# One shared transpose of the input rows for the normalised activations and the residual, with projection weights, norm scales and early PSUM banks rearranged to match

A Trainium2 kernel in raw Bass, reviewed for correctness before it was run.

## The reference

~~~python
import jax, jax.numpy as jnp
from jax import lax
import numpy as np
D_MODEL = 1024
BATCH = 1
SEQ = 256
DEPTH = 1
DEC_BATCH = 8
DEC_SEQ = 1
PAST_LEN = 1024
PAGE_SIZE = 128
POOL_WINDOWS = (2, 4, 8, 16)
N_POOL_GROUPS = len(POOL_WINDOWS)
POOL_GROUP_DIM = D_MODEL // 8
D_POOL = N_POOL_GROUPS * POOL_GROUP_DIM
POOL_STATE_LEN = max(POOL_WINDOWS) - 1
HEAD_DIM = 64
N_HEADS = D_MODEL // 128
D_ATT = N_HEADS * HEAD_DIM
Q_BLOCK = 128
FORGET_BIAS_INIT = 3.0
N_BRANCHES = 2
D_IN = D_POOL + 3 * D_ATT + N_HEADS + N_BRANCHES * D_MODEL
N_EXPERT_GROUPS = 4
EXPERTS_PER_GROUP = 8
N_EXPERTS = N_EXPERT_GROUPS * EXPERTS_PER_GROUP
TOP_K_IN_GROUP = 2
D_EXPERT = D_MODEL // 2
RMS_EPS = 1e-6
kernel_name = 'hybrid_pool_fox_hmoe_step'
def rmsnorm(x, g):
    xf = x.astype(jnp.float32)
    y = xf * lax.rsqrt(jnp.mean(xf * xf, axis=-1, keepdims=True) + RMS_EPS)
    return (y * g.astype(jnp.float32)).astype(x.dtype)
def split_projection(h, w_in, b_forget):
    z = h @ w_in
    o1 = D_POOL
    o2 = o1 + D_ATT
    o3 = o2 + D_ATT
    o4 = o3 + D_ATT
    o5 = o4 + N_HEADS
    u, q, k, v, f_logit, g_logit = jnp.split(z, [o1, o2, o3, o4, o5], axis=-1)
    head_shape = z.shape[:-1] + (N_HEADS, HEAD_DIM)
    logf = jax.nn.log_sigmoid((f_logit + b_forget).astype(jnp.float32))
    gates = g_logit.reshape(z.shape[:-1] + (N_BRANCHES, D_MODEL))
    return u, q.reshape(head_shape), k.reshape(head_shape), v.reshape(head_shape), logf, gates
def pool_mixer(u, prefix, start_pos, w_pool, pool_scale):
    B, T, _ = u.shape
    P = POOL_STATE_LEN
    ext = jnp.concatenate([prefix.astype(u.dtype), u], axis=1)
    cs = jnp.cumsum(ext.astype(jnp.float32), axis=1)
    cs = jnp.pad(cs, ((0, 0), (1, 0), (0, 0)))
    pos = start_pos + jnp.arange(T)
    uf = u.astype(jnp.float32)
    outs = []
    for g, w in enumerate(POOL_WINDOWS):
        lo, hi = g * POOL_GROUP_DIM, (g + 1) * POOL_GROUP_DIM
        win_sum = cs[:, P + 1:P + 1 + T, lo:hi] - cs[:, P + 1 - w:P + 1 - w + T, lo:hi]
        count = jnp.minimum(pos + 1, w).astype(jnp.float32)
        outs.append(win_sum / count[None, :, None] - uf[..., lo:hi])
    pooled = jnp.stack(outs, axis=2)
    mixed = jnp.einsum('btgc,gcd->btgd', pooled, w_pool.astype(jnp.float32)).reshape(B, T, D_POOL)
    mixed = mixed * pool_scale.astype(jnp.float32)
    return mixed.astype(u.dtype), ext[:, -P:]
def fox_block(q, c_q, q_pos, k, v, c_k, k_pos):
    s = jnp.einsum('bqhd,bkhd->bhqk', q.astype(jnp.float32), k.astype(jnp.float32)) * (HEAD_DIM ** -0.5)
    bias = jnp.transpose(c_q, (0, 2, 1))[:, :, :, None] - jnp.transpose(c_k, (0, 2, 1))[:, :, None, :]
    mask = k_pos[None, :] <= q_pos[:, None]
    s = jnp.where(mask[None, None], s + bias, -jnp.inf)
    p = jax.nn.softmax(s, axis=-1)
    return jnp.einsum('bhqk,bkhd->bqhd', p, v.astype(jnp.float32)).astype(v.dtype)
def fox_prompt(q, k, v, logf):
    B, T, H, Dh = q.shape
    c = jnp.cumsum(logf, axis=1)
    pos = jnp.arange(T)
    nb = T // Q_BLOCK
    qb = q.reshape(B, nb, Q_BLOCK, H, Dh).swapaxes(0, 1)
    cb = c.reshape(B, nb, Q_BLOCK, H).swapaxes(0, 1)
    pb = pos.reshape(nb, Q_BLOCK)
    out = lax.map(lambda a: fox_block(a[0], a[1], a[2], k, v, c, pos), (qb, cb, pb))
    return out.swapaxes(0, 1).reshape(B, T, H, Dh)
def fox_sample(q, k, v, logf, cache_k, cache_v, cache_logf, page_table):
    DB, T, H, Dh = q.shape
    past = page_table.shape[1] * PAGE_SIZE
    k_past = cache_k[page_table].reshape(DB, past, H, Dh)
    v_past = cache_v[page_table].reshape(DB, past, H, Dh)
    lf_past = cache_logf[page_table].reshape(DB, past, H)
    k_all = jnp.concatenate([k_past, k.astype(k_past.dtype)], axis=1)
    v_all = jnp.concatenate([v_past, v.astype(v_past.dtype)], axis=1)
    lf_all = jnp.concatenate([lf_past.astype(jnp.float32), logf], axis=1)
    c = jnp.cumsum(lf_all, axis=1)
    k_pos = jnp.arange(past + T)
    q_pos = past + jnp.arange(T)
    return fox_block(q, c[:, past:], q_pos, k_all, v_all, c, k_pos)
def merge_branches(pool_out, att_out, gate_logits, w_up_pool, w_up_att, w_out):
    B, T = pool_out.shape[:2]
    gates = jax.nn.sigmoid(gate_logits.astype(jnp.float32))
    y = gates[..., 0, :] * (pool_out @ w_up_pool).astype(jnp.float32) \
        + gates[..., 1, :] * (att_out.reshape(B, T, D_ATT) @ w_up_att).astype(jnp.float32)
    return y.astype(pool_out.dtype) @ w_out
def hier_moe(h, w_rg, b_rg, w_re, b_re, w_gate, w_up, w_down):
    B, T, D = h.shape
    N = B * T
    xf = h.reshape(N, D)
    gl = (xf @ w_rg).astype(jnp.float32) + b_rg.astype(jnp.float32)
    gprob = jax.nn.softmax(gl, axis=-1)
    g_idx = jnp.argmax(gl, axis=-1)
    g_w = jnp.take_along_axis(gprob, g_idx[:, None], axis=1)[:, 0]
    el = jnp.einsum('nd,gde->nge', xf, w_re).astype(jnp.float32) + b_re.astype(jnp.float32)
    el_sel = jnp.take_along_axis(el, g_idx[:, None, None], axis=1)[:, 0]
    top_v, top_i = lax.top_k(el_sel, TOP_K_IN_GROUP)
    top_w = jax.nn.softmax(top_v, axis=-1)
    within = jnp.sum(top_w[..., None] * jax.nn.one_hot(top_i, EXPERTS_PER_GROUP, dtype=jnp.float32), axis=1)
    gate = (g_w[:, None, None] * jax.nn.one_hot(g_idx, N_EXPERT_GROUPS, dtype=jnp.float32)[:, :, None]
            * within[:, None, :]).reshape(N, N_EXPERTS)
    def expert_step(acc, p):
        w1, w3, w2, ge = p
        hdn = jax.nn.silu(xf @ w1) * (xf @ w3)
        return acc + ge[:, None] * (hdn @ w2).astype(jnp.float32), None
    acc, _ = lax.scan(expert_step, jnp.zeros((N, D), jnp.float32), (w_gate, w_up, w_down, gate.T))
    return acc.astype(h.dtype).reshape(B, T, D)
def setup_inputs(seed: int = 0) -> dict:
    key = jax.random.key(seed)
    ks = jax.random.split(key, 24)
    n_pages = PAST_LEN // PAGE_SIZE
    n_used = DEC_BATCH * n_pages
    n_phys = n_used + max(n_used // 4, 1)
    nrm = jax.random.normal
    f32 = jnp.float32
    page_table = jax.random.permutation(ks[5], n_phys)[:n_used].reshape(DEC_BATCH, n_pages).astype(jnp.int32)
    return {
        'x_prompt': nrm(ks[0], (BATCH, SEQ, D_MODEL), f32),
        'x_sample': nrm(ks[1], (DEC_BATCH, DEC_SEQ, D_MODEL), f32),
        'cache_k': nrm(ks[2], (DEPTH, n_phys, PAGE_SIZE, N_HEADS, HEAD_DIM), f32),
        'cache_v': nrm(ks[3], (DEPTH, n_phys, PAGE_SIZE, N_HEADS, HEAD_DIM), f32),
        'cache_logf': jax.nn.log_sigmoid(FORGET_BIAS_INIT + 0.5 * nrm(ks[4], (DEPTH, n_phys, PAGE_SIZE, N_HEADS), f32)),
        'state_pool': nrm(ks[6], (DEPTH, DEC_BATCH, POOL_STATE_LEN, D_POOL), f32),
        'page_table': page_table,
        'norm_mix': 1.0 + 0.02 * nrm(ks[7], (DEPTH, D_MODEL), f32),
        'w_in': nrm(ks[8], (DEPTH, D_MODEL, D_IN), f32) * D_MODEL ** -0.5,
        'b_forget': FORGET_BIAS_INIT + 0.1 * nrm(ks[9], (DEPTH, N_HEADS), f32),
        'w_pool': nrm(ks[10], (DEPTH, N_POOL_GROUPS, POOL_GROUP_DIM, POOL_GROUP_DIM), f32) * POOL_GROUP_DIM ** -0.5,
        'pool_scale': 1.0 + 0.1 * nrm(ks[11], (DEPTH, D_POOL), f32),
        'w_up_pool': nrm(ks[12], (DEPTH, D_POOL, D_MODEL), f32) * D_POOL ** -0.5,
        'w_up_att': nrm(ks[13], (DEPTH, D_ATT, D_MODEL), f32) * D_ATT ** -0.5,
        'w_out': nrm(ks[14], (DEPTH, D_MODEL, D_MODEL), f32) * D_MODEL ** -0.5,
        'norm_ffn': 1.0 + 0.02 * nrm(ks[15], (DEPTH, D_MODEL), f32),
        'w_router_group': nrm(ks[16], (DEPTH, D_MODEL, N_EXPERT_GROUPS), f32) * D_MODEL ** -0.5,
        'b_router_group': 0.01 * nrm(ks[17], (DEPTH, N_EXPERT_GROUPS), f32),
        'w_router_expert': nrm(ks[18], (DEPTH, N_EXPERT_GROUPS, D_MODEL, EXPERTS_PER_GROUP), f32) * D_MODEL ** -0.5,
        'b_router_expert': 0.01 * nrm(ks[19], (DEPTH, N_EXPERT_GROUPS, EXPERTS_PER_GROUP), f32),
        'w_gate': nrm(ks[20], (DEPTH, N_EXPERTS, D_MODEL, D_EXPERT), f32) * D_MODEL ** -0.5,
        'w_up': nrm(ks[21], (DEPTH, N_EXPERTS, D_MODEL, D_EXPERT), f32) * D_MODEL ** -0.5,
        'w_down': nrm(ks[22], (DEPTH, N_EXPERTS, D_EXPERT, D_MODEL), f32) * D_EXPERT ** -0.5,
        'norm_final': 1.0 + 0.02 * nrm(ks[23], (D_MODEL,), f32),
    }
def reference(x_prompt, x_sample, cache_k, cache_v, cache_logf, state_pool, page_table,
              norm_mix, w_in, b_forget, w_pool, pool_scale, w_up_pool, w_up_att, w_out,
              norm_ffn, w_router_group, b_router_group, w_router_expert, b_router_expert,
              w_gate, w_up, w_down, norm_final):
    xp, xs = x_prompt, x_sample
    past = page_table.shape[1] * PAGE_SIZE
    kp_l, vp_l, lfp_l, poolp_l = [], [], [], []
    ks_l, vs_l, lfs_l, pools_l = [], [], [], []
    for l in range(DEPTH):
        h = rmsnorm(xp, norm_mix[l])
        u, q, k, v, logf, gl = split_projection(h, w_in[l], b_forget[l])
        zero_prefix = jnp.zeros((u.shape[0], POOL_STATE_LEN, D_POOL), u.dtype)
        pool_out, pool_new = pool_mixer(u, zero_prefix, 0, w_pool[l], pool_scale[l])
        att = fox_prompt(q, k, v, logf)
        xp = xp + merge_branches(pool_out, att, gl, w_up_pool[l], w_up_att[l], w_out[l])
        xp = xp + hier_moe(rmsnorm(xp, norm_ffn[l]), w_router_group[l], b_router_group[l],
                           w_router_expert[l], b_router_expert[l], w_gate[l], w_up[l], w_down[l])
        kp_l.append(k); vp_l.append(v); lfp_l.append(logf); poolp_l.append(pool_new)
        h = rmsnorm(xs, norm_mix[l])
        u, q, k, v, logf, gl = split_projection(h, w_in[l], b_forget[l])
        pool_out, pool_new = pool_mixer(u, state_pool[l], past, w_pool[l], pool_scale[l])
        att = fox_sample(q, k, v, logf, cache_k[l], cache_v[l], cache_logf[l], page_table)
        xs = xs + merge_branches(pool_out, att, gl, w_up_pool[l], w_up_att[l], w_out[l])
        xs = xs + hier_moe(rmsnorm(xs, norm_ffn[l]), w_router_group[l], b_router_group[l],
                           w_router_expert[l], b_router_expert[l], w_gate[l], w_up[l], w_down[l])
        ks_l.append(k); vs_l.append(v); lfs_l.append(logf); pools_l.append(pool_new)
    y_prompt = rmsnorm(xp, norm_final)
    y_sample = rmsnorm(xs, norm_final)
    return (y_prompt, y_sample,
            jnp.stack(kp_l), jnp.stack(vp_l), jnp.stack(lfp_l), jnp.stack(poolp_l),
            jnp.stack(ks_l), jnp.stack(vs_l), jnp.stack(lfs_l), jnp.stack(pools_l))
_drawn_inputs = setup_inputs
def setup_inputs(seed=0):
    import zlib
    import numpy as np
    out = dict(_drawn_inputs(seed))
    spreads = {}
    factors = {'cache_logf': 6.797,
     'b_router_group': 15.108,
     'b_router_expert': 13.207,
     'norm_final': 24.45,
     'norm_mix': 2.864,
     'norm_ffn': 3.51}
    for name, (base, spread) in spreads.items():
        noise = np.random.default_rng([zlib.crc32(name.encode()), seed]).standard_normal(out[name].shape)
        drawn = base * np.exp(spread * noise) if base else spread * noise
        out[name] = __import__('jax').numpy.asarray(drawn.astype(out[name].dtype))
    for name, factor in factors.items():
        out[name] = (out[name] * factor).astype(out[name].dtype)
    return out
~~~

## The kernel before

This version passed the check below.

Parts that the change does not touch are left out, as marked.

~~~python
import numpy as np
import concourse.bass as bass
from concourse import mybir
from contextlib import ExitStack
F32 = mybir.dt.float32
I32 = mybir.dt.int32
ALU = mybir.AluOpType
ACT = mybir.ActivationFunctionType
AX = mybir.AxisListType
P = 128
D = 1024
DK = D // P
SEQ = 256
PB = SEQ // P
NS = 8
TOK = SEQ + NS
TPAD = SEQ + 32
HEADS, HD = 8, 64
DC = HEADS * HD
CC = DC // P
PAGES = 8
NPHYS = 80
RUNS = 16
RLEN = P // RUNS
WINDOWS = (2, 4, 8, 16)
PLEN = 15
PAD = 16
F2 = 64 + 8
GROUPS, PER_GROUP = 4, 8
EXPERTS = GROUPS * PER_GROUP
FE = 512
FC = FE // P
EPS = 1e-6
QSCALE = HD ** -0.5
BIG = 1e30
C_U, C_Q, C_K, C_V = 0, 1, 2, 3
W_FORGET = 4 * DC
W_GATE = W_FORGET + HEADS
NT = 2 * DK
GPS = DC // P
CAP = 32
RANKS = 288
MAXOVER = 2 * TOK // CAP
QUART = D // 4
SROW = SEQ + 4 * CAP
SLOT = 4096
RING = 9
NSLOT = RING + 1
DEPTH = 3
FRONT = 6
LAST = EXPERTS - 1
ORDER = [(e, m) for e in range(LAST - 1) for m in range(3)] + [(LAST - 1, 0), (LAST - 1, 1), (LAST, 0), (LAST, 1), (LAST - 1, 2), (LAST, 2)]
def constants():
# ... lines 54 to 69 left out
    late = {
# ... lines 71 to 73 left out
        "first": np.tile(np.arange(EXPERTS, 0, -1.0), (P, 1)),
        "block": np.tile(np.arange(1, 9) * float(CAP), (P, 1)),
# ... lines 76 to 85 left out
def moe_constants():
    p = np.arange(P)
    token_at = np.concatenate([np.tile(np.arange(SEQ) * 1.0, (P, 1)), np.full((P, 4 * CAP), -1.0)], 1)
    for g in range(4):
        token_at[g * CAP:(g + 1) * CAP, SEQ + g * CAP:SEQ + g * CAP + NS] = SEQ + np.arange(NS)
    return {
        "rank": np.tile(np.arange(1, RANKS + 1) * 1.0, (P, 1)),
# ... lines 93 to 101 left out
def build(nc, t):
# ... lines 103 to 105 left out
    with ctx:
        def sb(name, shape, dt=F32):
            return ctx.enter_context(nc.sbuf_tensor(name, shape, dt))
        def sem(name):
            return ctx.enter_context(nc.semaphore(name))
# ... lines 111 to 126 left out
        C = {n: cpa[:, a:b].rearrange("p (g n) -> p g n", g=CC) for n, (a, b) in cp.items()}
# ... lines 128 to 138 left out
        E = {n: cea[:, a:b] for n, (a, b) in ce.items()}
        L = {n: cla[:, a:b] for n, (a, b) in cl.items()}
# ... lines 141 to 165 left out
        NFRONT = 7150
# ... lines 167 to 217 left out
        M = {n: cma[:, a:b] for n, (a, b) in cm.items()}
# ... lines 219 to 239 left out
        selS = temp(3 * 2 * CAP).rearrange("p (b c s) -> p b c s", b=3, c=2)
        lst = temp(1)
        selE = part[:, 0:3 * 2 * 2 * EXPERTS].rearrange("p (b c i e) -> p b c i e", b=3, c=2, i=2)
        normf = temp(D)
        blkI = sb("blkI", [1, 1 + 2 * MAXOVER], I32)
        psum = ctx.enter_context(nc.psum_tensor("bank", [P, 8 * 512], F32))
        bank = [psum[:, i * 512:(i + 1) * 512] for i in range(8)]
        BIG0, BIG1, PART, SUM, QB, CHAIN, SCORES, TR = range(8)
        PAIR, PAIRT = (SCORES, QB), (TR, SUM)
        XBANK = (BIG0, BIG1, SCORES, TR)
        RAWX = (PART, SUM, QB, CHAIN)
        GATHER, GATEUP, TDOWN, SACC, ACC = BIG0, PART, SUM, BIG1, QB
        acc = psum[:, ACC * 512:(ACC + 4) * 512].rearrange("p (q b n) -> p q b n", q=4, b=2)
        filled = [sem(f"bank{i}_filled") for i in range(8)]
        taken = [sem(f"bank{i}_taken") for i in range(8)]
        qd = nc.dram_tensor("q_scratch", [NS, DC], F32).ap()
        def proj(c):
            return [("proj", CC * c + n) for n in range(CC)]
        def keys(b):
            return [("keys", 4 * b + n) for n in range(4)]
        U, Q, K, V = (proj(c) for c in (C_U, C_Q, C_K, C_V))
        PLAN = Q[:2] + [("forget", 0)] + Q[2:3] + [("fsum", 0)] + Q[3:] + [("pages", 0)] + U[:1] + [("nat", C_Q)] + U[1:2] + [("forgetT", 0)] + U[2:3] + [("bias", 0)] + keys(0)[:1] + U[3:] + keys(0)[1:2]
        PLAN += K[:1] + keys(0)[2:3] + [("nat", C_U), ("psum", 0), ("psum", 1)] + K[1:2] + keys(0)[3:] + [("pool", 0), ("psum", 2)] + K[2:3] + keys(1)[:2] + K[3:] + keys(1)[2:] + [("psum", 3)]
        PLAN += V[:1] + [("nat", C_K), ("sprod", 0)] + keys(2)[:2] + V[1:2] + keys(2)[2:] + [("snew", 0)] + V[2:3] + [("scores", 0)] + keys(3)[:1] + V[3:] + [("smax", 0)]
        BESIDE = {0: [("nat", C_V), ("hnorm", 0)], 1: [("pT", 0)], 2: [("scores", 1), ("pv", 0)], 3: [("smax", 1)], 4: [("hnorm", 1)], 5: [("pT", 1), ("mix", 0), ("mix", 1)],
                  6: [("scores", 2), ("pv", 1), ("mix", 2), ("mix", 3)], 7: [("smax", 2)], 8: [("hnorm", 2), ("scores", 3)], 9: [("pT", 2)], 10: [("pv", 2), ("smax", 3)], 11: [("hnorm", 3)],
                  12: [("pT", 3), ("pv", 3)]}
        KEYS_AT = (13, 14, 16, 18, 19, 20, 22, 24, 26, 27, 28, 30, 31, 32)
# ... lines 268 to 274 left out
        WHO = ((C_U, C_U), (C_Q, C_K), (C_Q, C_K), (C_V, C_V))
# ... lines 276 to 283 left out
        STREAM = sorted(uses, key=lambda item: PLAN.index(uses[item][0]))
# ... lines 285 to 294 left out
        SLOT_BASE = list(slot_count)
        last_step += [PLAN.index(("pv", CC - 1)), PLAN.index(("merge", DK - 1)), PLAN.index(("merge", DK - 1)), PLAN.index(("route", 0))]
        QROW_AT = 1
        FREED = sorted(range(NSLOT), key=lambda q: last_step[q])
# ... lines 299 to 352 left out
        s_pages = [sem(f"slot{i}_pages_loaded") for i in range(FRONT)]
        in_xs, in_xp, in_ce, in_cl, in_nm, in_wf, in_pidx, in_pool, in_route, in_nf, in_lfp = (
            sem(n) for n in ("x_sample_in", "x_prompt_in", "early_consts_in", "late_consts_in", "norm_mix_in", "forget_weights_in",
                             "page_index_in", "pool_weights_in", "router_in", "norm_final_in", "page_forgets_in"))
        out_tok, out_pool, out_y = sem("prompt_rows_written"), sem("outputs_written_by_pool"), sem("y_written")
        l_dve = sem("dve_link")
        s_rt, s_half, s_prod, s_smp = (sem(n) for n in ("square_roots_ready", "first_half_squared", "half_products_ready", "sample_rows_combined"))
        out_ys = sem("y_sample_written")
        s_h2, s_xsq, s_xsum, s_nat = (sem(n) for n in ("rows_normalised", "chunk_squared", "chunk_squares_added", "residual_rows_turned"))
        s_x2, s_xraw, s_sums, s_roots = (sem(n) for n in ("raw_x_transposed", "raw_x_copied", "square_sums_copied", "roots_ready"))
        s_fin2, s_rsum = sem("second_block_ready"), sem("row_squares_summed")
        s_sq, l_act, s_pad = sem("mean_squares_ready"), sem("act_link"), sem("pads_set")
        s_fz, s_fexp, s_fw, s_fln, s_lf, s_lfd = (sem(n) for n in (
            "forget_logits_ready", "forget_exp", "forget_exp_plus_one", "forget_ln", "log_forget_ready", "page_forgets_summed"))
        s_ridx = sem("run_index_ready")
        s_xTs, in_bf = sem("x_sample_transposed"), sem("forget_bias_in")
        s_sqd, s_xT, s_rB, s_rootB, s_hT, s_diag, s_pif, s_pi, s_zero = (sem(n) for n in (
            "second_block_squared", "x_transposed", "roots_spread", "roots_spread_copied", "hT_ready", "roots_on_diagonal",
            "page_numbers_ready", "page_numbers_spread", "windows_padded"))
# ... lines 372 to 396 left out
        PAGE_LOADS = {}
# ... lines 398 to 402 left out
        LOADS = sorted(ready, key=lambda item: (ready[item], STREAM.index(item) if item in STREAM else -1))
        ident8 = ident[0:NS, 0:NS]
        BLOCKS = ((2, NS), (0, P), (1, P))
        BLOCKS_AT = 6
# ... lines 407 to 440 left out
        def _(sp):
            sp.dma_start(cea[:], t["c_early"]).then_inc(in_ce, 16)
            sp.dma_start(x[:, 0:PB, :], t["x_prompt"][0].rearrange("(b p) d -> p b d", p=P)).then_inc(in_xp, 16)
            sp.dma_start(x[0:NS, 2, :], t["x_sample"].rearrange("b s d -> (b s) d")).then_inc(in_xs, 16)
            for kind, a in LOADS:
                if kind == "q":
                    sp.wait_ge(s_qd, 16)
                    sp.dma_start(queries[a], qd[a].partition_broadcast(P)).then_inc(s_qb[a], 16)
                    continue
                item = kind, a
                for last in before[item]:
                    sp.wait_ge(*count_used(last))
                dst, done = slot[where[item]], s_slot[where[item]]
                if kind == "w" and a in (1, 2):
                    ks = slice(DK // 2 * (a - 1), DK // 2 * a)
                    sp.dma_start(dst.rearrange("p (k n) -> p k n", k=DK // 2),
                                 w_in[:, C_Q * DC:C_Q * DC + D].rearrange("(p k) n -> p k n", p=P)[:, ks]).then_inc(done, 16)
                elif kind in "wg":
                    first = W_GATE + a * DC if kind == "g" else a * DC
                    sp.dma_start(dst.rearrange("p (k n) -> p k n", k=DK), w_in[:, first:first + DC].rearrange("(p k) n -> p k n", p=P)).then_inc(done, 16)
                else:
                    src = (t["w_up_pool"][0] if a == 0 else t["w_up_att"][0]) if kind == "up" else t["w_out"][0][:, a * DC:(a + 1) * DC]
                    sp.dma_start(dst.rearrange("p (k n) -> p k n", k=CC if kind == "up" else DK), src.rearrange("(k p) n -> p k n", p=P)).then_inc(done, 16)
            for n, q in enumerate(FREED):
                if q < FRONT:
                    sp.wait_ge(*count_used([i for i in STREAM if where[i] == q][-1]))
                elif q == 6:
                    sp.wait_ge(*count_full("pv", CC - 1))
                    sp.wait_ge(out_tok, 16 * 3)
# ... lines 470 to 479 left out
            for n in range(NSLOT, len(ORDER)):
# ... lines 481 to 487 left out
                elif m == 0:
                    slot_used(n + 1)
                    for half in range(2):
                        for gu_half in range(2):
                            src = t[("w_gate", "w_up")[gu_half]][0, LAST].rearrange("(p k) f -> p k f", p=P)
                            ks = slice(4 * half, 4 * half + 4)
                            sp.dma_start(slot[home[LAST, gu_half]].rearrange("p (k n) -> p k n", k=DK)[:, ks], src[:, ks]).then_inc(s_last[2 * half + gu_half], 16)
                elif m == 2:
                    src = t["w_down"][0, LAST].rearrange("(g p c) n -> p g c n", g=2, p=P)
# ... lines 497 to 512 left out
            sp.wait_ge(out_ys, 16 * 2)
            sp.wait_ge(out_y, 16 * (PB + 2))
            sp.wait_ge(out_tok, 16 * 3)
            sp.wait_ge(out_pool, 16 * 6)
        @block.gpsimd
        def _(pool):
# ... lines 519 to 531 left out
            def gather_pages(i):
                for item in PAGE_LOADS.get(i, ()):
# ... lines 534 to 536 left out
                    g.indirect_dma_start(slot[where[item]], None, cache[kind].rearrange("g (q r) n -> (g q) (r n)", r=RLEN),
                                         bass.IndirectOffsetOnAxis(ridx[:, b:b + 1], 0), bounds_check=NPHYS * RUNS - 1).then_inc(s_pages[where[item]], 16)
            pool.wait_ge(s_ridx, 1)
            gather_forgets()
            pool.wait_ge(s_slot[where["w", 0]], 16)
# ... lines 542 to 582 left out
                    g.tensor_tensor(wr[:], wr[:], nffnK.unsqueeze(2).to_broadcast([P, DK, EXPERTS + GROUPS]), ALU.mult).then_inc(s_wr, 1)
                elif step == "m1":
                    pool.wait_ge(*count_full("mix", CC - 1))
                    pool.wait_ge(s_m1, 1)
                    g.memset(spread_p, 0.0).then_inc(s_blank, 1)
        @block.scalar
        def _(act):
            s = nc.scalar
            act.dma_start(pidx[:], t["page_table"].rearrange("b j -> j b"), allow_slow_non_contiguous=True).then_inc(in_pidx, 16)
            act.dma_start(nmix[:], t["norm_mix"][0].rearrange("(p k) -> p k", p=P)).then_inc(in_nm, 16)
            act.wait_ge(s_pad, 4)
            for r in (0, 64):
                act.dma_start(bf[r:r + HEADS], t["b_forget"].rearrange("o n -> n o")).then_inc(in_bf, 16)
            act.dma_start(wf[:, :, 0:HEADS], w_in[:, W_FORGET:W_FORGET + HEADS].rearrange("(p k) n -> p k n", p=P)).then_inc(in_wf, 16)
            def full(*label):
                act.wait_ge(*count_full(*label))
                return bank[turn[label][0]]
            links = [0]
            def link(ins):
                links[0] += 1
                ins.then_inc(l_act, 1)
                act.wait_ge(l_act, links[0])
            squared = [0]
# ... lines 606 to 612 left out
                s.activation(root[:, blocks], rowsq[:, blocks], ACT.Sqrt, bias=eps).then_inc(s_rt, 1)
            act.wait_ge(s_pad, 2)
            s.activation(warm, eps, ACT.Sqrt)
            for b, n in ((0, P), (2, NS)):
                act.wait_ge(*((in_xs, 16) if b == 2 else (in_xp, 16)))
                mean_square(b, n, sqout)
            act.wait_ge(s_sqd, 1)
            square_root(slice(0, 3), 2)
            act.wait_ge(s_rB, 1)
            s.copy(rootB, bank[CHAIN][:, 0:TOK]).then_inc(s_rootB, 1)
            for i in range(DK // 2):
                act.wait_ge(s_x2, i + 1)
                s.copy(xT[:, 2 * i:2 * i + 2, 0:SEQ], bank[RAWX[i]].rearrange("p (k n) -> p k n", k=2)).then_inc(s_xraw, 1)
            def late_loads():
                act.dma_start(cla[:], t["c_late"]).then_inc(in_cl, 16)
                act.dma_start(cpa[:], t["c_pool"]).then_inc(in_pool, 16)
                act.dma_start(state[0:NS * PLEN, :], t["state_pool"][0].rearrange("b j n -> (b j) n")).then_inc(in_pool, 16)
                act.dma_start(wpool[:], t["w_pool"][0].rearrange("g p n -> p g n")).then_inc(in_pool, 16)
                act.dma_start(psrow[0:CC], t["pool_scale"][0].rearrange("(g p) -> g p", p=P)).then_inc(in_pool, 16)
                act.dma_start(psrow[CC:], t["norm_ffn"][0].rearrange("(k p) -> k p", p=P)).then_inc(in_pool, 16)
            def router_loads():
                act.dma_start(nffn[:], t["norm_ffn"][0].rearrange("(p k) -> p k", p=P)).then_inc(in_route, 16)
                for g in range(GROUPS):
                    act.dma_start(wr[:, :, g * PER_GROUP:(g + 1) * PER_GROUP], t["w_router_expert"][0, g].rearrange("(k p) e -> p k e", p=P)).then_inc(in_route, 16)
                act.dma_start(wr[:, :, EXPERTS:], t["w_router_group"][0].rearrange("(k p) g -> p k g", p=P)).then_inc(in_route, 16)
                act.dma_start(br[:, 0:EXPERTS], t["b_router_expert"][0].rearrange("g e -> (g e)").partition_broadcast(P)).then_inc(in_route, 16)
                act.dma_start(br[:, EXPERTS:], t["b_router_group"].rearrange("o n -> (o n)").partition_broadcast(P)).then_inc(in_route, 16)
            late_loads()
            act.wait_ge(s_x2, DK // 2 + 1)
            s.copy(xT[:, :, SEQ:TOK], bank[SUM][:, 0:DK * NS].rearrange("p (k t) -> p k t", k=DK)).then_inc(s_xraw, 1)
            for step, a in PLAN:
                if step == "proj":
                    a, n = a // CC, a % CC
                    scale = QSCALE if a == C_Q else 1.0
                    src = full("proj", a, n)
                    dst = (uP[:, n, PAD:], qT[:, n], kT[:, n], mixedT[:, n, 0:SEQ])[a]
                    if n == 0 and a == C_U:
                        act.wait_ge(s_zero, 1)
                    s.activation(dst, src[:, 0:SEQ], ACT.Copy, scale=scale)
                    s.activation(sT[:, a, n], src[:, SEQ:TOK], ACT.Copy, scale=scale).then_inc(taken[turn["proj", a, n][0]], 1)
                elif step == "nat":
                    if a in (C_Q, C_V):
                        rows = slice(0, NS if a == C_Q else 4 * NS)
                        s.copy(samp[rows], full("natS", a)[rows]).then_inc(taken[CHAIN], 1)
                    if a == C_Q:
                        act.wait_ge(*count_taken("natS", C_Q))
                        act.dma_start(qd, samp[0:NS]).then_inc(s_qd, 16)
                    elif a == C_U:
                        s.copy(unew[0:PLEN], full("last")[0:PLEN]).then_inc(taken[SCORES], 1)
                    else:
                        for b in range(PB):
                            s.copy(tok[:, a - C_K, b], full("nat", a, b)[:]).then_inc(taken[turn["nat", a, b][0]], 1)
                    if a == C_V:
                        router_loads()
                elif step == "forget":
                    s.copy(fpart, full("forget")[:, 0:TOK]).then_inc(taken[PART], 1)
                elif step == "fsum":
                    act.wait_ge(s_fz, 1)
# ... lines 671 to 687 left out
                elif step == "dpv" and a % 4 == 3:
                    src = full("dpv", a // 4)
                    if a // 4:
                        act.wait_ge(*count_full("datt", a // 4 - 1))
                    s.copy(mk, src[:]).then_inc(taken[PART], 1)
                elif step == "mix":
                    src = full("mix", a)
# ... lines 695 to 788 left out
        def _(dve):
# ... lines 790 to 799 left out
            v.memset(rowsq[:], 1.0).then_inc(s_pad, 1)
            v.memset(ones, 1.0).then_inc(s_pad, 1)
            v.memset(bf[:], 0.0)
            v.memset(wf[:], 0.0).then_inc(s_pad, 1)
            v.memset(nmax, 0.0).then_inc(s_pad, 1)
            v.memset(xT[:, :, TOK:TPAD], 0.0).then_inc(s_pad, 1)
            def roots(blocks, squares, count):
                a, r, t2 = rowsq[:, blocks], root[:, blocks], rowt[:, blocks]
# ... lines 808 to 817 left out
            dve.wait_ge(in_ce, 16)
            v.tensor_scalar(ridx[:], bank[SUM][:, 0:NS], float(RUNS), E["row"], ALU.mult, ALU.add).then_inc(s_ridx, 1)
            dve.wait_ge(in_xp, 16)
            dve.wait_ge(s_pad, 2)
            v.scalar_tensor_tensor(sqout2, x[:, 1], 1.0 / D, x[:, 1], ALU.mult, ALU.mult, accum_out=rowsq[:, 1]).then_inc(s_sqd, 1)
            dve.wait_ge(s_sqd, 1)
            link(roots(slice(0, 3), 2, 1))
            v.memset(rowsq[:], 1.0).then_inc(s_pad, 1)
            for b, n in BLOCKS:
                ins = v.tensor_scalar(diag[0:n, b, 0:n], ident[0:n, 0:n], root[0:n, b], None, ALU.mult)
            ins.then_inc(s_diag, 1)
            dve.wait_ge(in_nm, 16)
            dve.wait_ge(s_xTs, 1)
            link(v.tensor_tensor(hT[:, :, SEQ:TOK], bank[QB][:, 0:DK * NS].rearrange("p (k t) -> p k t", k=DK),
                                 nmix[:].unsqueeze(2).to_broadcast([P, DK, NS]), ALU.mult))
            dve.wait_ge(s_rootB, 1)
            v.tensor_tensor(hT[:, :, SEQ:TOK], hT[:, :, SEQ:TOK], rootB[:, SEQ:TOK].unsqueeze(1).to_broadcast([P, DK, NS]), ALU.mult).then_inc(s_hT, 1)
            for k in range(DK):
                dve.wait_ge(s_xT, 1 + k // 2)
                src = bank[XBANK[k // 2]][:, (k % 2) * SEQ:(k % 2 + 1) * SEQ]
                v.scalar_tensor_tensor(hT[:, k, 0:SEQ], src, nmix[:, k:k + 1], rootB[:, 0:SEQ], ALU.mult, ALU.mult).then_inc(s_hT, 1)
            def add_squares(c):
                dve.wait_ge(s_xsq, c + 1)
# ... lines 841 to 843 left out
            def run_plan():
                for step, a in PLAN:
                    if step == "fsum":
                        dve.wait_ge(in_bf, 16 * 2)
                        v.tensor_scalar(f_z, full("fsum")[0:F2, 0:TOK], bf[:, 0:1], None, ALU.add).then_inc(s_fz, 1)
                        dve.wait_ge(s_fz, 1)
                        v.tensor_scalar(f_min, f_z, 0.0, None, ALU.min).then_inc(taken[CHAIN], 1)
                        dve.wait_ge(s_fexp, 1)
                        v.tensor_scalar(f_w, f_e, 1.0, None, ALU.add).then_inc(s_fw, 1)
# ... lines 853 to 866 left out
                    elif step == "forgetT":
                        src = full("forgetT")
                        link(v.tensor_scalar(cq, src[:, 0:16].rearrange("p (b n) -> p b n", b=2), -1.0, None, ALU.mult))
                        link(v.tensor_copy(lft[:, 0:2], src[:, 16:32].rearrange("p (b n) -> p b n", b=2)))
                        v.tensor_copy(lft[0:NS, 2], src[0:NS, 32:40]).then_inc(taken[CHAIN], 1)
                        dve.wait_ge(*count_taken("forgetT"))
                        v.tensor_tensor(lfd[0:NS, 0:NS * HEADS].rearrange("p (b h) -> p b h", b=NS), lft[0:NS, 2].unsqueeze(1).to_broadcast([NS, NS, HEADS]),
                                        ident8.unsqueeze(2).to_broadcast([NS, NS, HEADS]), ALU.mult).then_inc(s_lfd, 1)
                    elif step == "pages":
                        dve.wait_ge(in_lfp, 16 * NS)
# ... lines 877 to 880 left out
                    elif step == "lfd":
                        v.tensor_tensor(lfd[0:NS, 0:NS * HEADS].rearrange("p (b h) -> p b h", b=NS), lft[0:NS, 2].unsqueeze(1).to_broadcast([NS, NS, HEADS]),
                                        ident8.unsqueeze(2).to_broadcast([NS, NS, HEADS]), ALU.mult).then_inc(s_lfd, 1)
                    elif step == "bias":
                        src = full("bias")[:, 0:NS * HEADS].rearrange("p (b h) -> p b h", b=NS)
                        v.tensor_tensor(bias4, lfC, src.unsqueeze(2).to_broadcast([P, NS, RLEN, HEADS]), ALU.add).then_inc(taken[SCORES], 1)
                    elif step == "sprod":
                        dve.wait_ge(*count_taken("proj", C_K, CC - 1))
# ... lines 889 to 902 left out
                    elif step == "keys":
# ... lines 904 to 907 left out
                        dve.wait_ge(s_kprod, a + 1)
                        v.tensor_reduce(scs[:, b, 2 * pair:2 * pair + 2], ks.rearrange("p j (h d) -> p j h d", h=HEADS), AX.X, ALU.add).then_inc(s_kused, 1)
                    elif step == "m1":
                        dve.wait_ge(s_kused, 4 * NS)
# ... lines 912 to 914 left out
                    elif step == "dmax":
                        link(v.tensor_reduce(nmax, full("dmax", 0)[0:NS * HEADS, 0:P], AX.X, ALU.max, negate=True))
                        v.tensor_scalar(dg, ident[0:NS * HEADS, 0:NS * HEADS], nmax, None, ALU.mult).then_inc(taken[CHAIN], 1)
                    elif step == "dshift":
                        shift = full("dshift", 0)[:, 0:NS * HEADS].rearrange("p (b h) -> p b h", b=NS)
                        v.tensor_tensor(scs, scs, shift.unsqueeze(2).to_broadcast([P, NS, PAGES + 1, HEADS]), ALU.add).then_inc(taken[CHAIN], 1)
                    elif step == "dsums":
                        dve.wait_ge(s_pex, 1)
# ... lines 923 to 928 left out
                        for f in range(2):
                            r = slice(HD * f, HD * f + HD)
                            ins = v.reciprocal(prod[r, 1], dens.rearrange("p b (c f) -> p f c b", f=2)[r, f])
                        ins.then_inc(taken[SUM], 1)
                        dve.wait_ge(*count_taken("den"))
                    elif step == "datt":
                        four = slice(4 * a, 4 * a + 4)
                        link(v.tensor_tensor(prod[:, 0, :, four], full("datt", a)[:, 0:4 * CC].rearrange("p (c b) -> p c b", c=CC), prod[:, 0, :, four], ALU.add))
                        v.tensor_tensor(attT[:, :, SEQ + 4 * a:SEQ + 4 * a + 4], prod[:, 0, :, four], prod[:, 1, :, four], ALU.mult).then_inc(taken[CHAIN], 1)
                    elif step == "smax":
                        for f in range(2):
# ... lines 940 to 958 left out
                        dve.wait_ge(*count_taken("gate", a))
                        v.scalar_tensor_tensor(gates[:, a], gates[:, a], 1.0, full("up", a)[:, 0:TOK], ALU.add, ALU.mult).then_inc(taken[turn["up", a][0]], 1)
                    elif step == "merge":
                        dve.wait_ge(*count_taken("gate", DK + a))
                        dve.wait_ge(*count_taken("up", a))
                        v.scalar_tensor_tensor(gates[:, DK + a], gates[:, DK + a], 1.0, full("merge", a)[:, 0:TOK], ALU.add, ALU.mult).then_inc(taken[turn["merge", a][0]], 1)
                        dve.wait_ge(*count_taken("merge", a))
                        v.tensor_tensor(hT[:, a, 0:TOK], gates[:, a], gates[:, DK + a], ALU.add).then_inc(s_merge, 1)
                    elif step == "out":
                        dve.wait_ge(s_xraw, DK // 2 + 1)
                        for c in range(DK):
                            v.scalar_tensor_tensor(xT[:, c, 0:TOK], full("out", c)[:, 0:TOK], 0.5, xT[:, c, 0:TOK], ALU.mult, ALU.add).then_inc(taken[turn["out", c][0]], 1)
                            if c > 1:
                                add_squares(c - 1)
                    elif step == "norm":
                        dve.wait_ge(in_route, 16 * (GROUPS + 4))
                        dve.wait_ge(out_pool, 16 * 6)
                        dve.wait_ge(out_tok, 16 * 3)
                        v.memset(wE, 0.0)
                        link(v.memset(lg[:, 2], 0.0))
                        src = full("logits")
                        v.tensor_copy(rowsq[:, 0:2, 0], src[:, 108:110])
                        v.tensor_copy(rowsq[0:NS, 2], src[0:NS, 110:111]).then_inc(s_sums, 1)
                        dve.wait_ge(s_sums, 1)
                        link(v.tensor_scalar(halfroot, rowsq[:], EPS, -0.5, ALU.add, ALU.mult))
                        r, t2 = root[:], rowt[:]
# ... lines 985 to 987 left out
                        link(v.tensor_tensor(t2, t2, halfroot, ALU.mult))
                        v.scalar_tensor_tensor(r, t2, 1.5, r, ALU.add, ALU.mult).then_inc(s_roots, 1)
                        dve.wait_ge(s_roots, 1)
                    elif step == "route":
                        route()
# ... lines 993 to 1003 left out
            nq = nffn[:].rearrange("p (g c) -> p c g", c=2)
            def turned(n, first=False):
                dve.wait_ge(s_xt, n + 1)
                for c in range(2):
# ... lines 1008 to 1012 left out
            def route():
                src = full("logits")
                for b in (2, 0, 1):
                    n = rows_of[b]
                    ins = v.scalar_tensor_tensor(lg[0:n, b], src[0:n, 36 * b:36 * b + 36], root[0:n, b], br[0:n], ALU.mult, ALU.add)
                ins.then_inc(taken[PART], 1)
                dve.wait_ge(*count_taken("logits"))
                grp = lg[:, :, EXPERTS:]
# ... lines 1021 to 1153 left out
        def _(pe):
# ... lines 1155 to 1186 left out
            def turn_tokens(n):
# ... lines 1188 to 1190 left out
                last.then_inc(s_xt, 1)
            def gate_up(pair, ks):
                for k in ks:
                    for g in range(4):
# ... lines 1195 to 1224 left out
            def list_slots():
# ... lines 1226 to 1230 left out
                for q in range(4):
                    for b, c in pairs:
                        last = m.matmul(out[CAP * q:CAP * (q + 1), 0:2 * EXPERTS], selS[0:rows_of[b], b, c], selE[0:rows_of[b], b, c].rearrange("p i e -> p (i e)"),
                                        start=(b, c) == pairs[0], stop=(b, c) == pairs[-1])
                last.then_inc(filled[PART], 1)
            pe.wait_ge(s_pad, 4)
            m.matmul(bank[PART], wf[0:1, 0, HEADS:HEADS + 1].to_broadcast([1, P]), ones[0:1].unsqueeze(1).to_broadcast([1, 4, P]), start=True, stop=True)
            pe.wait_ge(in_ce, 16)
            pe.wait_ge(s_pif, 1)
            m.matmul(bank[SUM][:, 0:NS], E["pick"][0:PAGES], pidf[:], start=True, stop=True).then_inc(s_pi, 1)
            for _ in range(9):
                m.matmul(bank[TR][:, 0:P], ident, ident, start=True, stop=True)
            pe.wait_ge(in_xp, 16)
            xk = x[:].rearrange("t b (p k) -> t b k p", k=DK)
            for i in range(DK // 2):
                for k in (2 * i, 2 * i + 1):
                    for b in range(PB):
                        last = m.transpose(bank[XBANK[i]][:, (k % 2) * SEQ + b * P:(k % 2) * SEQ + (b + 1) * P], xk[:, b, k], ident)
                last.then_inc(s_xT, 1)
            pe.wait_ge(in_xs, 16)
            for k in range(DK):
                last = m.transpose(bank[QB][:, k * NS:(k + 1) * NS], xk[0:NS, 2, k], ident8)
            last.then_inc(s_xTs, 1)
            pe.wait_ge(s_pad, 3)
            pe.wait_ge(s_diag, 1)
            for b, n in BLOCKS:
                last = m.matmul(bank[CHAIN][:, b * P:b * P + n], ones[0:n], diag[0:n, b, 0:n], start=True, stop=True)
            last.then_inc(s_rB, 1)
            for i in range(DK // 2):
                if i == 1:
                    pe.wait_ge(s_ridx, 1)
                elif i == 2:
                    pe.wait_ge(s_hT, 1)
                elif i == 3:
                    pe.wait_ge(s_rootB, 1)
                for c in (2 * i, 2 * i + 1):
                    for b in range(PB):
                        last = m.transpose(bank[RAWX[i]][:, (c % 2) * SEQ + b * P:(c % 2) * SEQ + (b + 1) * P], x[:, b, c * P:(c + 1) * P], ident)
                last.then_inc(s_x2, 1)
            pe.wait_ge(s_pad, 6)
            for step, a in PLAN:
                if step == "proj":
                    a, n = a // CC, a % CC
                    if a == C_Q:
                        if n == 0:
                            w = wait_loaded(pe, "w", 1).rearrange("p (k n) -> p k n", k=DK // 2)
                            for c in range(CC):
                                out = free("proj", C_Q, c)
                                if c > 1:
                                    pe.wait_ge(s_hT, 2 * c + 3)
                                for k in range(4):
                                    if not c:
                                        pe.wait_ge(s_hT, max(k, 1) + 2)
                                    m.matmul(out[:, 0:TOK], w[:, k, c * P:(c + 1) * P], hT[:, k, 0:TOK], start=k == 0, stop=False)
                            pe.wait_ge(s_xraw, DK // 2)
                            for c in range(DK):
                                last = m.transpose(bank[SUM][:, c * NS:(c + 1) * NS], x[0:NS, 2, c * P:(c + 1) * P], ident8)
                            last.then_inc(s_x2, 1)
                            pe.wait_ge(s_hT, DK + 1)
                        w = wait_loaded(pe, "w", 2).rearrange("p (k n) -> p k n", k=DK // 2)
                        out = bank[turn["proj", C_Q, n][0]]
                        for k in range(4, DK):
                            last = m.matmul(out[:, 0:TOK], w[:, k - 4, n * P:(n + 1) * P], hT[:, k, 0:TOK], start=False, stop=k == DK - 1)
                        last.then_inc(filled[turn["proj", C_Q, n][0]], 1)
                        continue
                    out = free("proj", a, n)
                    for k in range(DK):
                        if a in (C_Q, C_K):
                            w = wait_loaded(pe, "w", 1 + k // 4).rearrange("p (k n) -> p k n", k=DK // 2)[:, k % 4, (a - C_Q) * DC + n * P:(a - C_Q) * DC + (n + 1) * P]
                        else:
                            w = wait_loaded(pe, "w", a).rearrange("p (k n) -> p k n", k=DK)[:, k, n * P:(n + 1) * P]
                        last = m.matmul(out[:, 0:TOK], w, hT[:, k, 0:TOK], start=k == 0, stop=k == DK - 1)
                    last.then_inc(filled[turn["proj", a, n][0]], 1)
                elif step == "nat":
                    pe.wait_ge(*count_taken("proj", a, CC - 1))
                    if a in (C_Q, C_V):
                        out = free("natS", a)
                        for n in range(CC):
                            rows, src = (NS, sT[:, C_Q, n]) if a == C_Q else (4 * NS, sT_all[:, n])
                            last = m.transpose(out[0:rows, n * P:(n + 1) * P], src, ident)
                        last.then_inc(filled[CHAIN], 1)
                    if a in (C_K, C_V):
                        src = kT if a == C_K else mixedT
# ... lines 1314 to 1318 left out
                    elif a == C_U:
                        out = free("last")
                        for n in range(CC):
                            last = m.transpose(out[0:PLEN, n * P:(n + 1) * P], uP[:, n, PAD + SEQ - PLEN:], ident)
                        last.then_inc(filled[SCORES], 1)
                        out = free("pool")
                        pe.wait_ge(in_pool, 16 * 5)
                        for n in range(CC):
                            m.matmul(out[:, n * NS:(n + 1) * NS], state[0:NS * PLEN, n * P:(n + 1) * P], C["state"][0:NS * PLEN, n], start=True, stop=True)
                        m.transpose(out[:, CC * NS:CC * NS + CC + DK], psrow[:], ident[0:CC + DK, 0:CC + DK]).then_inc(filled[QB], 1)
                elif step == "snew":
                    out = free("snew")
                    pe.wait_ge(s_prod2, 1)
                    m.matmul(out[:, 0:NS * HEADS], ones, prod.rearrange("p f c b -> p (f c b)"), start=True, stop=True).then_inc(filled[CHAIN], 1)
                elif step == "forget":
                    out = free("forget")
                    pe.wait_ge(in_wf, 16)
                    for k in range(DK):
                        g = 32 * (k % 4)
                        last = m.matmul(out[g:g + 32, 0:TOK], wf[:, k], hT[:, k, 0:TOK], start=k < 4, stop=k >= 4)
                    last.then_inc(filled[PART], 1)
                elif step == "fsum":
                    out = free("fsum")
                    pe.wait_ge(*count_taken("forget"))
                    m.matmul(out[0:F2, 0:TOK], E["sum8"], fpart, start=True, stop=True).then_inc(filled[CHAIN], 1)
                elif step == "forgetT":
                    out = free("forgetT")
# ... lines 1346 to 1572 left out
_INS = ["x_prompt", "x_sample", "cache_k", "cache_v", "cache_logf", "state_pool", "page_table", "norm_mix", "w_in", "b_forget",
        "w_pool", "pool_scale", "w_up_pool", "w_up_att", "w_out", "norm_ffn", "w_router_group", "b_router_group",
        "w_router_expert", "b_router_expert", "w_gate", "w_up", "w_down", "norm_final"]
_OUTS = [("y_prompt", (1, SEQ, D)), ("y_sample", (NS, 1, D)), ("new_k_prompt", (1, 1, SEQ, HEADS, HD)), ("new_v_prompt", (1, 1, SEQ, HEADS, HD)),
         ("new_logf_prompt", (1, 1, SEQ, HEADS)), ("new_pool_prompt", (1, 1, PLEN, DC)), ("new_k_sample", (1, NS, 1, HEADS, HD)),
         ("new_v_sample", (1, NS, 1, HEADS, HD)), ("new_logf_sample", (1, NS, 1, HEADS)), ("new_pool_sample", (1, NS, PLEN, DC))]
def kernel(**inputs):
# ... lines 1580 to 1587 left out
    t = {name: nc.dram_tensor(name, a.shape, mybir.dt.from_np(a.dtype), kind="ExternalInput").ap() for name, a in arrays.items()}
    for name, shape in _OUTS:
        t[name] = nc.dram_tensor(name, shape, F32, kind="ExternalOutput").ap()
# ... lines 1591 to 1594 left out
~~~

## The change

The kernel used to transpose the input rows twice: once in the "(p k)" feature order for the normalised `hT`, and once in "(k p)" order for the residual `xT`. The change loads `w_in`, the forget weights and `norm_mix` in "(k p)" order, so a single set of transposes in `PART`, `SUM`, `QB` and `CHAIN` serves both. The vector engine builds `hT` from those banks, then the scalar engine copies the same banks into `xT`. The sample rows move to `SCORES` and the spread roots to `TR`, and a few extra matmuls keep the tensor engine busy while it waits.

~~~diff
--- before.py
+++ after.py
@@ -245,10 +245,9 @@
         psum = ctx.enter_context(nc.psum_tensor("bank", [P, 8 * 512], F32))
         bank = [psum[:, i * 512:(i + 1) * 512] for i in range(8)]
         BIG0, BIG1, PART, SUM, QB, CHAIN, SCORES, TR = range(8)
         PAIR, PAIRT = (SCORES, QB), (TR, SUM)
-        XBANK = (BIG0, BIG1, SCORES, TR)
-        RAWX = (PART, SUM, QB, CHAIN)
+        XBANK = (PART, SUM, QB, CHAIN)
         GATHER, GATEUP, TDOWN, SACC, ACC = BIG0, PART, SUM, BIG1, QB
         acc = psum[:, ACC * 512:(ACC + 4) * 512].rearrange("p (q b n) -> p q b n", q=4, b=2)
         filled = [sem(f"bank{i}_filled") for i in range(8)]
         taken = [sem(f"bank{i}_taken") for i in range(8)]
@@ -358,9 +357,9 @@
         l_dve = sem("dve_link")
         s_rt, s_half, s_prod, s_smp = (sem(n) for n in ("square_roots_ready", "first_half_squared", "half_products_ready", "sample_rows_combined"))
         out_ys = sem("y_sample_written")
         s_h2, s_xsq, s_xsum, s_nat = (sem(n) for n in ("rows_normalised", "chunk_squared", "chunk_squares_added", "residual_rows_turned"))
-        s_x2, s_xraw, s_sums, s_roots = (sem(n) for n in ("raw_x_transposed", "raw_x_copied", "square_sums_copied", "roots_ready"))
+        s_xraw, s_sums, s_roots = (sem(n) for n in ("raw_x_copied", "square_sums_copied", "roots_ready"))
         s_fin2, s_rsum = sem("second_block_ready"), sem("row_squares_summed")
         s_sq, l_act, s_pad = sem("mean_squares_ready"), sem("act_link"), sem("pads_set")
         s_fz, s_fexp, s_fw, s_fln, s_lf, s_lfd = (sem(n) for n in (
             "forget_logits_ready", "forget_exp", "forget_exp_plus_one", "forget_ln", "log_forget_ready", "page_forgets_summed"))
@@ -453,12 +452,12 @@
                 dst, done = slot[where[item]], s_slot[where[item]]
                 if kind == "w" and a in (1, 2):
                     ks = slice(DK // 2 * (a - 1), DK // 2 * a)
                     sp.dma_start(dst.rearrange("p (k n) -> p k n", k=DK // 2),
-                                 w_in[:, C_Q * DC:C_Q * DC + D].rearrange("(p k) n -> p k n", p=P)[:, ks]).then_inc(done, 16)
+                                 w_in[:, C_Q * DC:C_Q * DC + D].rearrange("(k p) n -> p k n", p=P)[:, ks]).then_inc(done, 16)
                 elif kind in "wg":
                     first = W_GATE + a * DC if kind == "g" else a * DC
-                    sp.dma_start(dst.rearrange("p (k n) -> p k n", k=DK), w_in[:, first:first + DC].rearrange("(p k) n -> p k n", p=P)).then_inc(done, 16)
+                    sp.dma_start(dst.rearrange("p (k n) -> p k n", k=DK), w_in[:, first:first + DC].rearrange("(k p) n -> p k n", p=P)).then_inc(done, 16)
                 else:
                     src = (t["w_up_pool"][0] if a == 0 else t["w_up_att"][0]) if kind == "up" else t["w_out"][0][:, a * DC:(a + 1) * DC]
                     sp.dma_start(dst.rearrange("p (k n) -> p k n", k=CC if kind == "up" else DK), src.rearrange("(k p) n -> p k n", p=P)).then_inc(done, 16)
             for n, q in enumerate(FREED):
@@ -588,13 +587,13 @@
         @block.scalar
         def _(act):
             s = nc.scalar
             act.dma_start(pidx[:], t["page_table"].rearrange("b j -> j b"), allow_slow_non_contiguous=True).then_inc(in_pidx, 16)
-            act.dma_start(nmix[:], t["norm_mix"][0].rearrange("(p k) -> p k", p=P)).then_inc(in_nm, 16)
+            act.dma_start(nmix[:], t["norm_mix"][0].rearrange("(k p) -> p k", p=P), allow_slow_non_contiguous=True).then_inc(in_nm, 16)
             act.wait_ge(s_pad, 4)
             for r in (0, 64):
                 act.dma_start(bf[r:r + HEADS], t["b_forget"].rearrange("o n -> n o")).then_inc(in_bf, 16)
-            act.dma_start(wf[:, :, 0:HEADS], w_in[:, W_FORGET:W_FORGET + HEADS].rearrange("(p k) n -> p k n", p=P)).then_inc(in_wf, 16)
+            act.dma_start(wf[:, :, 0:HEADS], w_in[:, W_FORGET:W_FORGET + HEADS].rearrange("(k p) n -> p k n", p=P)).then_inc(in_wf, 16)
             def full(*label):
                 act.wait_ge(*count_full(*label))
                 return bank[turn[label][0]]
             links = [0]
@@ -618,12 +617,9 @@
                 mean_square(b, n, sqout)
             act.wait_ge(s_sqd, 1)
             square_root(slice(0, 3), 2)
             act.wait_ge(s_rB, 1)
-            s.copy(rootB, bank[CHAIN][:, 0:TOK]).then_inc(s_rootB, 1)
-            for i in range(DK // 2):
-                act.wait_ge(s_x2, i + 1)
-                s.copy(xT[:, 2 * i:2 * i + 2, 0:SEQ], bank[RAWX[i]].rearrange("p (k n) -> p k n", k=2)).then_inc(s_xraw, 1)
+            s.copy(rootB, bank[TR][:, 0:TOK]).then_inc(s_rootB, 1)
             def late_loads():
                 act.dma_start(cla[:], t["c_late"]).then_inc(in_cl, 16)
                 act.dma_start(cpa[:], t["c_pool"]).then_inc(in_pool, 16)
                 act.dma_start(state[0:NS * PLEN, :], t["state_pool"][0].rearrange("b j n -> (b j) n")).then_inc(in_pool, 16)
@@ -637,10 +633,11 @@
                 act.dma_start(wr[:, :, EXPERTS:], t["w_router_group"][0].rearrange("(k p) g -> p k g", p=P)).then_inc(in_route, 16)
                 act.dma_start(br[:, 0:EXPERTS], t["b_router_expert"][0].rearrange("g e -> (g e)").partition_broadcast(P)).then_inc(in_route, 16)
                 act.dma_start(br[:, EXPERTS:], t["b_router_group"].rearrange("o n -> (o n)").partition_broadcast(P)).then_inc(in_route, 16)
             late_loads()
-            act.wait_ge(s_x2, DK // 2 + 1)
-            s.copy(xT[:, :, SEQ:TOK], bank[SUM][:, 0:DK * NS].rearrange("p (k t) -> p k t", k=DK)).then_inc(s_xraw, 1)
+            for i in range(DK // 2):
+                act.wait_ge(s_hT, 2 * i + 3)
+                s.copy(xT[:, 2 * i:2 * i + 2, 0:SEQ], bank[XBANK[i]].rearrange("p (k n) -> p k n", k=2)).then_inc(s_xraw, 1)
             for step, a in PLAN:
                 if step == "proj":
                     a, n = a // CC, a % CC
                     scale = QSCALE if a == C_Q else 1.0
@@ -827,9 +824,10 @@
                 ins = v.tensor_scalar(diag[0:n, b, 0:n], ident[0:n, 0:n], root[0:n, b], None, ALU.mult)
             ins.then_inc(s_diag, 1)
             dve.wait_ge(in_nm, 16)
             dve.wait_ge(s_xTs, 1)
-            link(v.tensor_tensor(hT[:, :, SEQ:TOK], bank[QB][:, 0:DK * NS].rearrange("p (k t) -> p k t", k=DK),
+            v.tensor_copy(xT[:, :, SEQ:TOK], bank[SCORES][:, 0:DK * NS].rearrange("p (k t) -> p k t", k=DK))
+            link(v.tensor_tensor(hT[:, :, SEQ:TOK], bank[SCORES][:, 0:DK * NS].rearrange("p (k t) -> p k t", k=DK),
                                  nmix[:].unsqueeze(2).to_broadcast([P, DK, NS]), ALU.mult))
             dve.wait_ge(s_rootB, 1)
             v.tensor_tensor(hT[:, :, SEQ:TOK], hT[:, :, SEQ:TOK], rootB[:, SEQ:TOK].unsqueeze(1).to_broadcast([P, DK, NS]), ALU.mult).then_inc(s_hT, 1)
             for k in range(DK):
@@ -964,9 +962,9 @@
                         v.scalar_tensor_tensor(gates[:, DK + a], gates[:, DK + a], 1.0, full("merge", a)[:, 0:TOK], ALU.add, ALU.mult).then_inc(taken[turn["merge", a][0]], 1)
                         dve.wait_ge(*count_taken("merge", a))
                         v.tensor_tensor(hT[:, a, 0:TOK], gates[:, a], gates[:, DK + a], ALU.add).then_inc(s_merge, 1)
                     elif step == "out":
-                        dve.wait_ge(s_xraw, DK // 2 + 1)
+                        dve.wait_ge(s_xraw, DK // 2)
                         for c in range(DK):
                             v.scalar_tensor_tensor(xT[:, c, 0:TOK], full("out", c)[:, 0:TOK], 0.5, xT[:, c, 0:TOK], ALU.mult, ALU.add).then_inc(taken[turn["out", c][0]], 1)
                             if c > 1:
                                 add_squares(c - 1)
@@ -1240,34 +1238,26 @@
             m.matmul(bank[SUM][:, 0:NS], E["pick"][0:PAGES], pidf[:], start=True, stop=True).then_inc(s_pi, 1)
             for _ in range(9):
                 m.matmul(bank[TR][:, 0:P], ident, ident, start=True, stop=True)
             pe.wait_ge(in_xp, 16)
-            xk = x[:].rearrange("t b (p k) -> t b k p", k=DK)
             for i in range(DK // 2):
+                if i == 1:
+                    pe.wait_ge(s_ridx, 1)
                 for k in (2 * i, 2 * i + 1):
                     for b in range(PB):
-                        last = m.transpose(bank[XBANK[i]][:, (k % 2) * SEQ + b * P:(k % 2) * SEQ + (b + 1) * P], xk[:, b, k], ident)
+                        last = m.transpose(bank[XBANK[i]][:, (k % 2) * SEQ + b * P:(k % 2) * SEQ + (b + 1) * P], x[:, b, k * P:(k + 1) * P], ident)
                 last.then_inc(s_xT, 1)
             pe.wait_ge(in_xs, 16)
             for k in range(DK):
-                last = m.transpose(bank[QB][:, k * NS:(k + 1) * NS], xk[0:NS, 2, k], ident8)
+                last = m.transpose(bank[SCORES][:, k * NS:(k + 1) * NS], x[0:NS, 2, k * P:(k + 1) * P], ident8)
             last.then_inc(s_xTs, 1)
             pe.wait_ge(s_pad, 3)
             pe.wait_ge(s_diag, 1)
             for b, n in BLOCKS:
-                last = m.matmul(bank[CHAIN][:, b * P:b * P + n], ones[0:n], diag[0:n, b, 0:n], start=True, stop=True)
+                last = m.matmul(bank[TR][:, b * P:b * P + n], ones[0:n], diag[0:n, b, 0:n], start=True, stop=True)
             last.then_inc(s_rB, 1)
-            for i in range(DK // 2):
-                if i == 1:
-                    pe.wait_ge(s_ridx, 1)
-                elif i == 2:
-                    pe.wait_ge(s_hT, 1)
-                elif i == 3:
-                    pe.wait_ge(s_rootB, 1)
-                for c in (2 * i, 2 * i + 1):
-                    for b in range(PB):
-                        last = m.transpose(bank[RAWX[i]][:, (c % 2) * SEQ + b * P:(c % 2) * SEQ + (b + 1) * P], x[:, b, c * P:(c + 1) * P], ident)
-                last.then_inc(s_x2, 1)
+            for _ in range(12):
+                m.matmul(bank[BIG0][:, 0:P], ident, ident, start=True, stop=True)
             pe.wait_ge(s_pad, 6)
             for step, a in PLAN:
                 if step == "proj":
                     a, n = a // CC, a % CC
@@ -1281,13 +1271,10 @@
                                 for k in range(4):
                                     if not c:
                                         pe.wait_ge(s_hT, max(k, 1) + 2)
                                     m.matmul(out[:, 0:TOK], w[:, k, c * P:(c + 1) * P], hT[:, k, 0:TOK], start=k == 0, stop=False)
+                            pe.wait_ge(s_hT, DK + 1)
                             pe.wait_ge(s_xraw, DK // 2)
-                            for c in range(DK):
-                                last = m.transpose(bank[SUM][:, c * NS:(c + 1) * NS], x[0:NS, 2, c * P:(c + 1) * P], ident8)
-                            last.then_inc(s_x2, 1)
-                            pe.wait_ge(s_hT, DK + 1)
                         w = wait_loaded(pe, "w", 2).rearrange("p (k n) -> p k n", k=DK // 2)
                         out = bank[turn["proj", C_Q, n][0]]
                         for k in range(4, DK):
                             last = m.matmul(out[:, 0:TOK], w[:, k - 4, n * P:(n + 1) * P], hT[:, k, 0:TOK], start=False, stop=k == DK - 1)
~~~

## The check

The check is the build for the chip, then a run in the instruction-level simulator with its race detector on. The run must end, and the outputs must be finite and agree with the reference within bounds. The ways it can end:

A. it passes
B. a data race: two accesses to the same memory (SBUF, PSUM or DRAM) that nothing orders, a PSUM bank conflict among them
C. a semaphore race: a wait that different increments can meet, or an increment or clear that is not ordered with a wait and can change what the wait sees
D. deadlock or hang: instructions wait on each other for ever, whether the build finds the cycle, the simulator stops, or the run times out
E. NaN or inf turns up in an output or on the way
F. wrong values: finite, but they differ from the reference by more than the check allows
G. a read of memory that was never written or still holds another tile's data, or an access out of bounds
H. the build refuses the kernel: no space, an operand or instruction that the hardware rules do not allow, or a check of the builder such as low-precision accumulation
I. the chip stops the program with an error

## The review, before the run

**Feature order.** `hT[p, k]` now holds feature k*128+p.
- Its multiplier `nmix` is loaded with "(k p) -> p k".
- Its contraction partners are the two Q/K halves, the generic `kind in "wg"` load (U, V and gates) and `wf`. All three now use "(k p) n -> p k n".
- `xT` was already in this order. `w_up_pool`, `w_up_att` and `w_out` already use "(k p)", and `merge` overwrites `hT` by output chunk. The MoE's "(p k)" loads pair with `nffn`, not with this `hT`.
- No visible consumer keeps the old order. The new sums differ only in rounding.

**DMA legality.** The `nmix` load has 4-byte runs and carries `allow_slow_non_contiguous=True`, as `pidx` does. That is 1024 elements, far below any descriptor limit in the Trainium skill's DMA page. The `w_in` and `wf` loads keep a contiguous last dim.

**PART, SUM, QB, CHAIN.**
- The earlier contents are a PE-only warm-up in `PART` and the page numbers in `SUM[:, 0:NS]`. DVE reads the latter before `s_ridx`, and PE waits `s_ridx` at `i == 1`, before it writes `SUM`.
- DVE raises `s_ridx` before it needs `s_xTs` or any `s_xT`, so the earlier wait makes no cycle.
- `s_hT` counts 1 for the samples, then k+2 for each chunk. ACT's `s_hT, 2 * i + 3` gives 3, 5, 7, 9, which is exactly when both chunks of bank i have been read.
- ACT therefore reads bank i while DVE reads a later bank. The Trainium skill's PSUM page makes even two readers of one bank and quadrant a collision, and this order avoids it.
- PE reuses these banks only after `pe.wait_ge(s_hT, DK + 1)` and `pe.wait_ge(s_xraw, DK // 2)`, both before the first `forget` or `fsum`.

**BIG0, BIG1, SCORES, TR.** The old waits show that the four Q groups live here, since the old `RAWX` banks were still being read during the first half.
- `BIG0` holds only PE warm-ups.
- `SCORES` is read by DVE before `s_hT` reaches 1.
- `TR` is read by ACT, which raises `s_rootB`. DVE waits on that before `s_hT` 1.
- PE's first Q matmul waits for `s_hT` 3, which covers both reads.
- The three root matmuls fill columns 0:264 of `TR`, and ACT reads exactly 0:TOK = 264.

**xT.** DVE writes columns SEQ:TOK and ACT writes 0:SEQ.
- The sample `tensor_copy` has no increment of its own, but the next DVE instruction is inside `link(...)`, whose completion DVE waits for. The passing code uses the same pattern for `rowsq` before `s_sums`. This closes the same-engine read-after-write hazard of the skill's VectorE page.
- The `out` step now waits `s_xraw, DK // 2` = 4, matching the four ACT copies.
- The pad memset is earlier on the same DVE queue and touches other columns.

**Deadlock.** ACT gives `s_rootB` before its new `s_hT` waits. DVE needs `in_nm`, `s_xTs`, `s_rootB` and `s_xT` to raise `s_hT`. PE needs `s_diag`, which DVE raises before waiting on `s_xTs`. `late_loads()` contains no waits.

**Earlier late loads.** They now follow the `rootB` copy rather than the raw-x copies. The scratch squares are already ordered before them through `s_rt`, `s_diag` and `s_rB`, so an alias would have to involve buffers that were still live in the old version too.

**Removed names.** `s_x2` and `RAWX` vanish from every visible use.

**Least trust.** The ACT copies from banks DVE has just read, and their release through `s_xraw`, deserve the least trust. The numbers close there. What remains is code not shown: an alias of `xT`, or a leftover wait for five `s_xraw` increments.

Chances: A 90%, B 3%, C 1%, D 2%, E 0.5%, F 2%, G 0.5%, H 1%, I 0%.

Forecast: A

## The result

The version passed the check. It also gave the right result on a Trainium2 chip.

## Which parts matter

Each of these was run through the same check:

- the change without its part at lines 457 to 592 (from `w_in[:, C_Q * DC:C_Q * DC + D].rearrange("(p k) n -> p k n", p=P)[:, k`) of the kernel before: gave wrong values ("output 0 (1, 256, 1024): relative error 1.391e+00 (under 2e-2 is asked for); farthest at (0, 131, 502): 27.420555114746094 for -116.97847747802734 / output 1 (8, 1, 1024): relative error 1.393e+00 (under 2e-2 is asked for); farthest at (5, 0, 452): 73.61184692382812 for -70.63078308105469 / output 2 (1, 1, 256, 8, 64): relative error 1.415e+00 (under 2e-2 is asked for); farthest at (0, 0, 220, 5, 7): 8.079139709472656 for -11.351167678833008")

## Why

**Feature order.** One set of transposes, `x[:, b, k * P:(k + 1) * P]`, now feeds both `hT` and `xT`, so `hT[p, k]` holds feature k*128+p. Everything that meets `hT` along that axis must use the same order. The change moves the two Q/K halves, the `kind in "wg"` load and `wf` to "(k p) n -> p k n", and `nmix` to "(k p) -> p k".

The partial run decides this point. Without the part at lines 457 to 592, which holds the weight loads and `nmix` but not `wf`, outputs 0, 1 and 2 came out finite with relative errors of 1.391, 1.393 and 1.415. Two unrelated vectors of equal size differ by a relative √2, about 1.414. That fits a contraction that pairs each activation with another feature's weight. With the part in place the check passes.

**Two readers of each bank.** DVE reads bank i for chunks 2i and 2i+1, then ACT copies it.
- `s_hT` is 1 after the samples and k+2 after chunk k, so chunk 2i+1 gives 2i+3.
- `act.wait_ge(s_hT, 2 * i + 3)` waits for 3, 5, 7 and 9, so ACT starts on a bank only after DVE has left it.
- With `2 * i + 2`, ACT could read beside DVE's second chunk, an unordered pair on one bank (not run).

**Release of the banks.** PE passes `pe.wait_ge(s_hT, DK + 1)` and `pe.wait_ge(s_xraw, DK // 2)` inside the first Q step. `("forget", 0)`, which refills `PART`, comes later in `PLAN`. The four ACT copies bring `s_xraw` to exactly 4. If the `out` step had kept `DK // 2 + 1`, DVE would have waited for a fifth increment that no longer exists (not run).

**Page numbers in SUM.** DVE reads `bank[SUM][:, 0:NS]` into `ridx`. PE now transposes into `SUM` at `i == 1`, and `pe.wait_ge(s_ridx, 1)` was moved in front of it. DVE raises `s_ridx` before it needs any transpose, so no cycle forms. Without the moved wait, the read and the overwrite would be unordered (not run).

**TR and SCORES.** The roots now lie in `TR` and the sample rows in `SCORES`, two banks that, by the old waits, the four Q groups fill.
- ACT raises `s_rootB` after reading `TR`.
- DVE waits for that before it raises `s_hT` to 1, and it has read `SCORES` by then.
- PE's first Q matmul waits for `s_hT` 3, so both reads are over.

**Sample columns of xT.** A DVE `tensor_copy` replaces the removed transposes and the ACT copy. It has no increment, but the linked `tensor_tensor` behind it is waited for, and DVE is also the engine that updates `xT` at `out`. The four ACT copies write only columns 0:SEQ.

**Not settled.** The partial run took out the weight loads and `nmix` together. A stale order of `nmix` alone would be quieter. Its entries spread by about 2% around their mean, which suggests an error near 0.02·√2 ≈ 0.028 in `hT`, not far above the bound of 2e-2 (not run). No run tests the `wf` edit, the moved waits or the twelve `BIG0` matmuls alone. The ordering arguments rest on the code and the clean full run.

## On a chip

A simulator pass leaves open whether the new overlap, with ACT copying one bank while DVE reads the next, stays free of PSUM collisions under real engine timing; that such collisions give errors or wrong data rests on the PSUM skill page cited in the review. For this version the reported Trainium2 run gave the right result, and the code orders the readers by semaphore counts, not by timing. Nothing shown tells whether it runs faster.

## The review in hindsight

The forecast was right. Two steps decided it: the list of every partner of `hT` that had to move to "(k p)", which the partial run confirms for the weight loads and `nmix` taken together, and the count "`s_hT, 2 * i + 3` gives 3, 5, 7, 9", which closes the sharing of banks between DVE and ACT.

One step was right but left its ground unsaid. On the earlier `late_loads()` the review says that an alias "would have to involve buffers that were still live in the old version too". In the old code ACT first waited for all four raw-x groups. PE filled the third of these after `pe.wait_ge(s_hT, 1)`, so the old loads also followed DVE's sample products. The new loads have no wait after `s_rB` in front of them, so that ordering was lost. The products touch `nmix`, `rootB` and `hT`, which the chunk products or the projections still used after the old loads could start, so the review's sentence holds, though it names none of these buffers. The clean run with the race detector agrees.

## What to carry to other kernels

When the order of a contracted axis changes, list every operand that meets it, weights, side weights and per-feature scales, and check that each load changed with it; here leaving the weight loads and the scale behind gave finite values with errors near √2. When one PSUM bank and quadrant gets a second reader on another engine, count the first reader's increments and have the second wait for a number that is reached only once the first one's use has ended. When copies are added or removed, recount every wait on their semaphore, and when a wait goes away, look at what later instructions it had been ordering.
